# A change to a kernel

A Trainium2 kernel in Tile. Each change is traced through the code before it is run; then its result is given, and at the end why.

## The inputs

From the reference program:

~~~python
D_MODEL = 1024
BATCH = 1
SEQ = 256
DEPTH = 2
GDN_HEADS = 8
GDN_DK = 128
GDN_DV = 128
GDN_QK = GDN_HEADS * GDN_DK
GDN_WIDTH = GDN_HEADS * GDN_DV
GDN_CONV_CH = 2 * GDN_QK + GDN_WIDTH
CONV_WIDTH = 5
CHUNK = 64
DIFF_HEADS = 8
DIFF_DH = 64
DIFF_DV = 2 * DIFF_DH
DIFF_QK = DIFF_HEADS * 2 * DIFF_DH
DIFF_WIDTH = DIFF_HEADS * DIFF_DV
Q_BLOCK = 128
ROPE_THETA = 500000.0
ROPE_DIM = DIFF_DH // 4
EPS = 1e-6
_SEG = (GDN_QK, GDN_QK, GDN_WIDTH, 4 * GDN_HEADS, GDN_WIDTH,
        DIFF_QK, DIFF_QK, DIFF_WIDTH, DIFF_WIDTH, D_MODEL, D_MODEL)
N_IN = sum(_SEG)
SPLIT_IDX = tuple(sum(_SEG[:i + 1]) for i in range(len(_SEG) - 1))
kernel_name = "hybrid_gdn_diffattn_gated_merge_encoder"
_drawn_inputs = setup_inputs
def setup_inputs(seed: int = 0) -> dict:
    key = jax.random.key(seed)
    ks = jax.random.split(key, 16)
    f32 = jnp.float32
    x = jax.random.normal(ks[0], (BATCH, SEQ, D_MODEL), f32)
    positions = (jnp.arange(SEQ, dtype=jnp.int32)[None, :]
                 + jax.random.randint(ks[1], (BATCH, 1), 0, 4096, dtype=jnp.int32))
    norm_w = 1.0 + 0.02 * jax.random.normal(ks[2], (DEPTH, D_MODEL), f32)
    w_in = jax.random.normal(ks[3], (DEPTH, D_MODEL, N_IN), f32) * D_MODEL ** -0.5
    conv_w = jax.random.normal(ks[4], (DEPTH, CONV_WIDTH, GDN_CONV_CH), f32) * CONV_WIDTH ** -0.5
    a_log = jnp.log(jax.random.uniform(ks[5], (DEPTH, 2, GDN_HEADS), f32, 1.0, 16.0))
    dt = jnp.exp(jax.random.uniform(ks[6], (DEPTH, 2, GDN_HEADS), f32, math.log(1e-3), math.log(1e-1)))
    dt_bias = dt + jnp.log(-jnp.expm1(-dt))
    gdn_norm_w = 1.0 + 0.02 * jax.random.normal(ks[7], (DEPTH, GDN_DV), f32)
    diff_lambda = 0.1 * jax.random.normal(ks[8], (DEPTH, 4, DIFF_DH), f32)
    diff_subln_w = 1.0 + 0.02 * jax.random.normal(ks[9], (DEPTH, DIFF_DV), f32)
    w_pa = jax.random.normal(ks[10], (DEPTH, GDN_WIDTH, D_MODEL), f32) * GDN_WIDTH ** -0.5
    w_pb = jax.random.normal(ks[11], (DEPTH, DIFF_WIDTH, D_MODEL), f32) * DIFF_WIDTH ** -0.5
    w_out = jax.random.normal(ks[12], (DEPTH, D_MODEL, D_MODEL), f32) * D_MODEL ** -0.5
    final_norm_w = 1.0 + 0.02 * jax.random.normal(ks[13], (D_MODEL,), f32)
    return {"x": x, "positions": positions, "norm_w": norm_w, "w_in": w_in, "conv_w": conv_w,
            "a_log": a_log, "dt_bias": dt_bias, "gdn_norm_w": gdn_norm_w,
            "diff_lambda": diff_lambda, "diff_subln_w": diff_subln_w, "w_pa": w_pa,
            "w_pb": w_pb, "w_out": w_out, "final_norm_w": final_norm_w}
def setup_inputs(seed=0):
    import zlib
    import numpy as np
    out = dict(_drawn_inputs(seed))
    spreads = {}
    factors = {'norm_w': 2.785,
     'gdn_norm_w': 6.407,
     'diff_lambda': 3.625,
     'diff_subln_w': 8.0,
     'final_norm_w': 2.739}
    for name, (base, spread) in spreads.items():
        noise = np.random.default_rng([zlib.crc32(name.encode()), seed]).standard_normal(out[name].shape)
        drawn = base * np.exp(spread * noise) if base else spread * noise
        out[name] = __import__('jax').numpy.asarray(drawn.astype(out[name].dtype))
    for name, factor in factors.items():
        out[name] = (out[name] * factor).astype(out[name].dtype)
    return out
~~~

## The kernel

This version passes the check below.

~~~python
import math
from contextlib import ExitStack, nullcontext
import concourse.bass as bass
import concourse.tile as tile
from concourse import mybir
from concourse._compat import with_exitstack
F32 = mybir.dt.float32
F32R = mybir.dt.float32r
I32 = mybir.dt.int32
AF = mybir.ActivationFunctionType
ALU = mybir.AluOpType
AX = mybir.AxisListType
PSUM = bass.MemoryType.PSUM
DRAM = bass.MemoryType.DRAM
P = 128
DM = 1024
KT = DM // P
SEQ = 256
NM = SEQ // P
DEPTH = 2
NH = 8
TAPS = 5
DH = 64
RD = 8
EPS = 1e-6
HP = None
WARM = 1
BIG = -1.0e30
INV_FREQ = [
    1.0,
    0.1939227432012558,
    0.03760603070259094,
    0.007292664609849453,
    0.0014142135623842478,
    0.00027424818836152554,
    5.3182957344688475e-05,
    1.0313385246263351e-05,
]
TWO_PI_A = 6.28125
TWO_PI_B = 1.93500518798828125e-3
TWO_PI_C = 2.0 * math.pi - TWO_PI_A - TWO_PI_B
C_QA, C_KA, C_VA, C_AB, C_ZA = 0, 1024, 2048, 3072, 3104
C_QB, C_KB, C_VB, C_ZB, C_GA, C_GB = 4128, 5152, 6176, 7200, 8224, 9248
@with_exitstack
def hybrid_encoder(
    ctx: ExitStack,
    tc: tile.TileContext,
    x: bass.AP,
    positions: bass.AP,
    norm_w: bass.AP,
    w_in: bass.AP,
    conv_w: bass.AP,
    a_log: bass.AP,
    dt_bias: bass.AP,
    gdn_norm_w: bass.AP,
    diff_lambda: bass.AP,
    diff_subln_w: bass.AP,
    w_pa: bass.AP,
    w_pb: bass.AP,
    w_out: bass.AP,
    final_norm_w: bass.AP,
    out: bass.AP,
):
    nc = tc.nc
    V, S, G, T = nc.vector, nc.scalar, nc.gpsimd, nc.tensor
    def pool(name, bufs=1, space=None):
        kw = {} if space is None else {"space": space}
        return ctx.enter_context(tc.tile_pool(name=name, bufs=bufs, **kw))
    const = pool("const")
    wpool = pool("wpool")
    big = pool("big")
    work = pool("work", 2)
    small = pool("small", 2)
    ps_p = pool("ps_p", 4, PSUM)
    ps_c = pool("ps_c", 2, PSUM)
    ps_m = pool("ps_m", 2, PSUM)
    dram = pool("dram", 2, DRAM)
    def bank(name):
        return ps_m.tile([P, 512], F32, tag="m", name=name)
    def banks2(name):
        return [ps_p.tile([P, 512], F32, tag="p", name=f"{name}{i}") for i in range(2)]
    def bank_c(name):
        return ps_c.tile([P, 512], F32, tag="c", name=name)
    def mid(ap, n):
        return ap.unsqueeze(1).to_broadcast([ap.shape[0], n] + list(ap.shape[1:]))
    def last(ap, n):
        return ap.unsqueeze(ap.ndim).to_broadcast(list(ap.shape) + [n])
    mark = {}
    ident = const.tile([P, P], F32, name="ident")
    tri = const.tile([P, 2, P], F32, name="tri")
    G.memset(ident, 1.0)
    G.affine_select(out=ident, in_=ident, compare_op=ALU.is_equal, fill=0.0,
                    base=0, pattern=[[1, P]], channel_multiplier=-1)
    id2 = const.tile([64, 32], F32, name="id2")
    V.tensor_tensor(id2, ident[0:64, 0:32], ident[0:64, 32:64], ALU.add)
    G.memset(tri, 1.0)
    for d, sg in ((0, 1), (1, -1)):
        G.affine_select(out=tri[:, d, :], in_=tri[:, d, :], compare_op=ALU.is_ge,
                        fill=0.0, base=0, pattern=[[sg, P]], channel_multiplier=-sg)
    mhalf = const.tile([P, 16], F32, name="mhalf")
    phalf = const.tile([P, 16], F32, name="phalf")
    G.memset(mhalf, -0.5)
    G.memset(phalf, 0.5)
    pos_i = const.tile([P, NM], I32, name="pos_i")
    with nc.allow_non_contiguous_dma(reason="one position per partition"):
        G.dma_start(out=pos_i, in_=positions.rearrange("o (m p) -> p (o m)", p=P))
    def e4(name, tag):
        return [big.tile([P, NM, 512], F32, tag=tag, name=f"{name}_{i}", bufs=2) for i in range(2)]
    def heads4(ap):
        return ap.rearrange("p (h e) -> p h e", e=P)
    def rsqrt_rows(dst, src, scale, n, power=None):
        pre = small.tile([P, 16], F32, tag="rspre", name="rspre")
        G.tensor_scalar(pre[:, :n], src, scale, EPS, ALU.mult, ALU.add)
        mark["pow"] = G.tensor_tensor(dst, pre[:, :n], (power or mhalf)[:, :n], ALU.pow).ins
    def norm_row(w_row, nm):
        row = work.tile([P, DM], F32, tag="w4c", name=f"wr_{nm}", bufs=3)
        nc.scalar.dma_start(out=row[0:1, :], in_=w_row.unsqueeze(0))
        wb = [bank(f"wb_{nm}{i}") for i in range(2)]
        for i in range(2):
            T.matmul(wb[i], tri[0:1, 0, :], row[0:1, 512 * i : 512 * i + 512], start=True, stop=True)
        return wb
    def norm_weights(w_row, nm):
        wb = work.tile([P, DM], F32, tag="w4c", name=f"wb_{nm}", bufs=3)
        nc.sync.dma_start(out=wb, in_=w_row.partition_broadcast(P))
        return [wb[:, :512], wb[:, 512:]]
    def norm_tiles(nm, m):
        return (work.tile([P, DM], F32, tag="w4c", name=f"h_{nm}{m}", bufs=3),
                small.tile([P, 1], F32, tag="xr", name=f"xr_{nm}{m}"),
                small.tile([P, 2], F32, tag="xss", name=f"xss_{nm}{m}"))
    def norm_factor(xt_, m, h, r, ss, halves_):
        for i in halves_:
            sq = S.activation(h[:, 512 * i : 512 * i + 512], xt_[i][:, m, :], AF.Square,
                              accum_out=ss[:, i : i + 1]).ins
        G.tensor_tensor(r, ss[:, 0:1], ss[:, 1:2], ALU.add)
        rsqrt_rows(r, r, 1.0 / DM, 1)
        return sq
    def normed(xt_, wb, m, nm, after=None):
        h, r, ss = norm_tiles(nm, m)
        sq = norm_factor(xt_, m, h, r, ss, range(2))
        for i in range(2):
            cs = slice(512 * i, 512 * i + 512)
            with behind(after):
                hh = V.scalar_tensor_tensor(h[:, cs], xt_[i][:, m, :], r, wb[i],
                                            ALU.mult, ALU.mult).ins
        mark["norm", m] = sq, hh
        return h
    def split_T(dst, src, m, nm, bank=bank, w=None):
        pt = bank(f"pt_{nm}{m}")
        for j in range(4):
            tr = T.transpose(pt[:, j * P : (j + 1) * P], src[:, j, :], ident).ins
        mark["turn"] = tr
        ptv = pt.rearrange("p (j t) -> p j t", j=4)
        hi = dst[:, 0, :, m * P : (m + 1) * P]
        lo = dst[:, 1, :, m * P : (m + 1) * P]
        if w is None:
            a_ = S.copy(hi, ptv).ins
            mark["split"] = a_, V.tensor_tensor(lo, ptv, hi.bitcast(F32), ALU.subtract).ins
        else:
            S.activation(hi, ptv, AF.Copy, scale=w)
            V.scalar_tensor_tensor(lo, ptv, w, hi.bitcast(F32), ALU.mult, ALU.subtract)
    def pair(nm):
        return [big.tile([P, 2, 4, SEQ], F32R, tag="p8", name=f"{nm}_{i}", bufs=4) for i in range(2)]
    def behind(ins):
        return nullcontext() if ins is None else tc.issue_after(ins)
    def weights(w, c0, n, nm, homes=(None,) * 4, ahead=True, later=None, spare=()):
        for kp in range(4):
            act, dve = (later or {}).get(kp, (None, None))
            with tc.high_priority(offset=HP) if ahead and homes[kp] is None else nullcontext():
                if homes[kp] is not None:
                    hi, lo = homes[kp][:, 0], homes[kp][:, 1]
                else:
                    hi = wpool.tile([P, 2, 512], F32R, tag="hi", name=f"hi_{nm}{kp}", bufs=2)
                    lo = wpool.tile([P, 2, 512], F32R, tag="lo", name=f"lo_{nm}{kp}", bufs=2)
                if kp in spare:
                    raw = work.tile([P, 2, 512], F32, tag="w4a", name=f"raw_{nm}{kp}", bufs=2)
                else:
                    raw = wpool.tile([P, 2, 512], F32, tag="raw", name=f"raw_{nm}{kp}", bufs=3)
                nc.sync.dma_start(
                    out=raw[:, :, :n],
                    in_=w[kp * 256 : (kp + 1) * 256, c0 : c0 + n].rearrange("(k p) c -> p k c", p=P))
                with behind(act):
                    S.copy(hi[:, :, :n], raw[:, :, :n])
                with behind(dve):
                    V.tensor_tensor(lo[:, :, :n], raw[:, :, :n], hi[:, :, :n].bitcast(F32),
                                    ALU.subtract)
            for k in range(2):
                yield 2 * kp + k, hi[:, k, :n], lo[:, k, :n]
    def proj_tm(act, w, c0, n, evac, nm, places=(None,) * 4):
        accs = banks2(f"pp_{nm}")
        for kt, hi, lo in weights(w, c0, n, nm, places):
            for m in range(NM):
                ts_ = slice(m * P, (m + 1) * P)
                o = accs[m][:, :n]
                T.matmul(o, act[kt // 4][:, 0, kt % 4, ts_], hi, start=kt == 0, stop=False)
                T.matmul(o, act[kt // 4][:, 0, kt % 4, ts_], lo, start=False, stop=False)
                mark["proj"] = T.matmul(o, act[kt // 4][:, 1, kt % 4, ts_], hi, start=False,
                                        stop=kt == KT - 1).ins
        for m in range(NM):
            evac(m, accs[m][:, :n])
    def homes(tags, nm):
        for tag, n in tags:
            t_ = big.tile([P, n, 2, 2, 512], F32R, tag=tag, name=f"w{tag}_{nm}")
            for k in range(n):
                yield t_[:, k]
    def proj_by_tile(act, w, c0, evac, nm, places, later=None, turn=None, spare=(), between=None):
        accs = banks2(f"pp_{nm}")
        ws = []
        parts = weights(w, c0, 512, nm, places, ahead=False, later=later, spare=spare)
        if between is None:
            ws.extend(parts)
        for m in range(NM):
            ts_ = slice(m * P, (m + 1) * P)
            o = accs[m]
            for kt in range(KT):
                if len(ws) == kt:
                    if kt == 2:
                        between()
                    ws.append(next(parts))
                hi, lo = ws[kt][1:]
                if kt == 6 and turn and turn(m):
                    mark["proj"] = turn(m)
                ah, al = (act[kt // 4][:, part, kt % 4, ts_] for part in range(2))
                for a_, w_ in ((ah, hi), (ah, lo), (al, hi)):
                    with behind(mark.get("proj")):
                        mark["proj"] = T.matmul(o, a_, w_, start=kt == 0 and a_ is ah and w_ is hi,
                                                stop=kt == KT - 1 and a_ is al).ins
            evac(m, o)
            yield
    def proj_fm(act, w, c0, evac, nm):
        accs = [a.rearrange("p (b t) -> p b t", b=2) for a in banks2(f"pf_{nm}")]
        for kt, hi, lo in weights(w, c0, 512, nm, later=mark.pop("later", None)):
            for b in range(4):
                cs = slice(b * P, (b + 1) * P)
                o = accs[b // 2][:, b % 2, :]
                first = kt == 0 and b % 2 == 0
                done = kt == KT - 1 and b % 2 == 1
                T.matmul(o, hi[:, cs], act[kt // 4][:, 0, kt % 4, :], start=first, stop=False,
                         skip_group_check=True)
                T.matmul(o, hi[:, cs], act[kt // 4][:, 1, kt % 4, :], start=False, stop=False,
                         skip_group_check=True)
                T.matmul(o, lo[:, cs], act[kt // 4][:, 0, kt % 4, :], start=False, stop=done,
                         skip_group_check=True)
        for i in range(2):
            evac(accs[i], 2 * i)
    blk = lambda b: slice(32 * b, 32 * b + 32)
    halves = (slice(0, 64), slice(64, P))
    def silu2(dst, ps):
        S.activation(dst, ps, AF.Tanh, scale=0.5)
        V.scalar_tensor_tensor(dst, dst, 1.0, ps, ALU.add, ALU.mult)
    def srcdst(d, mm):
        return (2 * mm, 2 * mm + 1) if d == 0 else (2 * mm + 1, 2 * mm)
    U_ = big.tile([P, 2, 16, P], F32, name="U_")
    zeros = U_[:, 0, 0:4, :].rearrange("p t i -> p (t i)")
    V.memset(zeros, 0.0)
    idle = bank_c("idle")
    for _ in range(WARM):
        T.matmul(idle, U_[:, 0, 0, :], zeros, start=True, stop=True)
    wb = norm_row(norm_w[0], "n0")
    xt = e4("xt0", "ex")
    xdr = x[0].rearrange("(m p) (i d) -> p i m d", p=P, i=2)
    for m in range(NM):
        for i in range(2):
            nc.sync.dma_start(out=xt[i][:, m, :], in_=xdr[:, i, m, :])
    def prenorm(m, xt_, wb_, l_, after=None):
        h = normed(xt_, wb_, m, f"n{l_}", after)
        for i in range(2):
            split_T(hT[i], heads4(h[:, 512 * i : 512 * i + 512]), m, f"h{l_}{i}", bank_c)
            mark["turn", m, i], mark["split", m, i] = mark["turn"], mark["split"]
    hT = pair("hT0")
    prenorm(0, xt, wb, 0)
    for l in range(DEPTH):
        lam0 = 0.8 - 0.6 * math.exp(-0.3 * l)
        wl = w_in[l]
        vb = e4(f"vb{l}", "ev")
        def evac_v(i):
            def evac(m, ps):
                S.copy(vb[i][:, m, :], ps)
            return evac
        places = list(homes((("A", 1), ("ktm", 1), ("vtm", 1), ("B", 1)), f"vb{l}"))
        later, between = {}, None
        if l == 0:
            def between():
                prenorm(1, xt, wb, 0, mark["split", 0, 1][1])
                for kp in range(1, 4):
                    later[kp] = None, mark["norm", 1][1]
        else:
            later = {0: (None, mark["evac_o", 1, 0]), 1: (mark["norm", 0][0], mark["norm", 0][1]),
                     2: mark["norm", 0], 3: mark["split", 0, 0]}
            mark["later"] = {0: mark["norm", 1], 1: mark["norm", 1]}
        for _ in proj_by_tile(hT, wl, C_VB, evac_v(0), f"vb{l}0", places,
                              later=later, spare=(1, 3), between=between,
                              turn=lambda m: None if m or not l else mark["turn", 1, 0]):
            pass
        if l == 0:
            norms = mark["pow"]
            with tc.issue_after(norms):
                G.memset(U_, 0.0)
            pos_f = const.tile([P, NM], F32, name="pos_f")
            with tc.issue_after(mark["norm", 1][1]):
                V.tensor_copy(pos_f, pos_i)
            freq = const.tile([P, RD], F32, name="freq")
            for i, f in enumerate(INV_FREQ):
                V.memset(freq[:, i : i + 1], f)
            ang = const.tile([P, NM, RD], F32, name="ang")
            for m in range(NM):
                V.tensor_scalar(ang[:, m, :], freq, pos_f[:, m : m + 1], None, ALU.mult)
            turns = const.tile([P, NM, RD], F32, name="turns")
            turns_i = const.tile([P, NM, RD], I32, name="turns_i")
            V.tensor_scalar(turns, ang, 1.0 / (2.0 * math.pi), None, ALU.mult)
            V.tensor_copy(turns_i, turns)
            V.tensor_copy(turns, turns_i)
            for c in (TWO_PI_A, TWO_PI_B, TWO_PI_C):
                V.scalar_tensor_tensor(ang, turns, -c, ang, ALU.mult, ALU.add)
            PI_IN = 3.1415925
            V.tensor_scalar(ang, ang, PI_IN, -PI_IN, ALU.min, ALU.max)
            sin = const.tile([P, NM, RD], F32, name="sin")
            cos = const.tile([P, NM, RD], F32, name="cos")
            ang2 = const.tile([P, NM, RD], F32, name="ang2")
            over = const.tile([P, NM, RD], F32, name="over")
            V.tensor_scalar(ang2, ang, math.pi / 2, None, ALU.add)
            V.tensor_scalar(over, ang2, math.pi, None, ALU.is_gt)
            V.scalar_tensor_tensor(ang2, over, -2.0 * math.pi, ang2, ALU.mult, ALU.add)
            V.tensor_scalar(ang2, ang2, PI_IN, -PI_IN, ALU.min, ALU.max)
        cw_rows = work.tile([TAPS * 24, P], F32, tag="cwr", name=f"cwr{l}", bufs=1)
        nc.sync.dma_start(out=cw_rows, in_=conv_w[l].rearrange("t (b c) -> (t b) c", c=P))
        cw_ps = bank_c(f"cwps{l}")
        T.transpose(cw_ps[:, : TAPS * 24], cw_rows, ident[: TAPS * 24, : TAPS * 24])
        cw = small.tile([P, TAPS, 24], F32, tag="cw", name=f"cw{l}")
        V.tensor_copy(cw.rearrange("p t b -> p (t b)"), cw_ps[:, : TAPS * 24])
        prm = small.tile([P, 2, 16], F32, tag="prm", name=f"prm{l}")
        with tc.issue_after(norms):
            G.dma_start(out=prm[:, 0, :],
                        in_=a_log[l].rearrange("d h -> (d h)").partition_broadcast(P))
        with tc.issue_after(norms):
            G.dma_start(out=prm[:, 1, :],
                        in_=dt_bias[l].rearrange("d h -> (d h)").partition_broadcast(P))
        nega = small.tile([P, 16], F32, tag="nega", name=f"nega{l}")
        S.activation(nega, prm[:, 0, :], AF.Exp)
        V.tensor_scalar(nega, nega, -1.0, None, ALU.mult)
        nw = small.tile([P, 2], F32, tag="nw", name=f"nw{l}")
        with nc.allow_non_contiguous_dma(reason="one weight per partition"):
            with tc.issue_after(norms):
                G.dma_start(out=nw[:, 0:1], in_=gdn_norm_w[l].unsqueeze(1))
            with tc.issue_after(norms):
                G.dma_start(out=nw[:, 1:2], in_=diff_subln_w[l].unsqueeze(1))
        lp = work.tile([P, 4, DH], F32, tag="w2c", name=f"lp{l}", bufs=3)
        with tc.issue_after(norms):
            G.dma_start(out=lp.rearrange("p a b -> p (a b)"),
                        in_=diff_lambda[l].rearrange("a b -> (a b)").partition_broadcast(P))
        lq = work.tile([P, 2, DH], F32, tag="w2c", name=f"lq{l}", bufs=3)
        for i in range(2):
            V.tensor_tensor(lq[:, i, :], lp[:, 2 * i, :], lp[:, 2 * i + 1, :], ALU.mult)
        ls = small.tile([P, 2], F32, tag="ls", name=f"ls{l}")
        V.tensor_reduce(ls, lq, AX.X, ALU.add)
        ls_ = S.activation(ls, ls, AF.Exp).ins
        if l == 0:
            for t_, a_ in ((sin, ang), (cos, ang2)):
                with tc.issue_after(ls_):
                    ls_ = S.activation(t_, a_, AF.Sin).ins
        neglam = small.tile([P, 1], F32, tag="neglam", name=f"neglam{l}")
        V.scalar_tensor_tensor(neglam, ls[:, 1:2], -lam0, ls[:, 0:1], ALU.add, ALU.subtract)
        sqj = work.tile([P, P], F32, tag="sqj", name=f"sqj{l}", bufs=1)
        qkT = [big.tile([P, 2, 4, SEQ], F32, tag="p8", name=f"qkT{l}_{i}", bufs=4) for i in range(2)]
        def qk_part(s_, i):
                def evac_qk(m, ps):
                    st = work.tile([P, 512], F32, tag="w2a", name=f"stg{l}{s_}{i}{m}", bufs=2)
                    S.copy(st, ps)
                    g_ = st.rearrange("p (g e) -> p g e", e=DH)
                    x12 = g_[:, :, 0 : 2 * RD].rearrange("p g (x r) -> p g x r", x=2)
                    both = lambda t_: mid(mid(t_[:, m, :], 2), 8)
                    r4 = small.tile([P, 2, 8, 2, RD], F32, tag="r4", name=f"r4{l}{s_}{i}{m}", bufs=1)
                    V.tensor_tensor(r4[:, 0], x12, both(cos), ALU.mult)
                    V.tensor_tensor(r4[:, 1], x12, both(sin), ALU.mult)
                    V.tensor_tensor(x12[:, :, 0], r4[:, 0, :, 0], r4[:, 1, :, 1], ALU.subtract)
                    V.tensor_tensor(x12[:, :, 1], r4[:, 0, :, 1], r4[:, 1, :, 0], ALU.add)
                    pt = bank(f"qkt{l}{m}{s_}{i}")
                    for b in range(4):
                        T.transpose(pt[:, b * P : (b + 1) * P], st[:, b * P : (b + 1) * P], ident)
                    S.mul(qkT[i][:, s_, :, m * P : (m + 1) * P],
                          pt.rearrange("p (b t) -> p b t", b=4), (DH ** -0.5, 1.0)[s_])
                proj_tm(hT, wl, (C_QB, C_KB)[s_] + 512 * i, 512, evac_qk, f"qk{l}{s_}{i}")
        def vb_part(i):
            proj_tm(hT, wl, C_VB + 512 * i, 512, evac_v(i), f"vb{l}{i}")
        ab = small.tile([P, NM, 32], F32, tag="ab", name=f"ab{l}")
        wab = wpool.tile([P, 2, 512], F32, tag="raw", name=f"wab{l}", bufs=3)
        wab = wab.rearrange("p a b -> p (a b)")[:, : KT * 32].rearrange("p (k c) -> p k c", k=KT)
        nc.sync.dma_start(out=wab, in_=wl[:, C_AB : C_AB + 32].rearrange("(k p) c -> p k c", p=P))
        wabr = wpool.tile([P, 2, 512], F32R, tag="hi", name=f"wabr{l}", bufs=2)
        wabr = wabr.rearrange("p a b -> p (a b)")[:, : KT * 64].rearrange("p (k c) -> p k c", k=KT)
        late = mark["norm", 1] if l else (None, None)
        with behind(late[0]):
            S.copy(wabr[:, :, 0:32], wab)
        with behind(late[1]):
            V.tensor_tensor(wabr[:, :, 32:64], wab, wabr[:, :, 0:32].bitcast(F32), ALU.subtract)
        abp = ps_p.tile([P, 512], F32, tag="p", name=f"abp{l}")
        for kt in range(KT):
            for part in range(2):
                T.matmul(abp[0:64, :SEQ], wabr[:, kt, :], hT[kt // 4][:, part, kt % 4, :],
                         start=kt == 0 and part == 0, stop=kt == KT - 1 and part == 1)
        abT = work.tile([64, SEQ], F32, tag="w2c", name=f"abT{l}", bufs=3)
        S.copy(abT, abp[0:64, :SEQ])
        abq = bank_c(f"abq{l}")
        for m in range(NM):
            T.matmul(abq[:, m * 32 : (m + 1) * 32], abT[:, m * P : (m + 1) * P], id2,
                     start=True, stop=True)
        V.tensor_copy(ab.rearrange("p m c -> p (m c)"), abq[:, :64])
        a_ = small.tile([P, NM, 32], F32, tag="ga_", name=f"ga_{l}")
        V.tensor_scalar(a_[:, :, 0:16], ab[:, :, 0:16], -1.0, None, ALU.mult)
        V.tensor_tensor(a_[:, :, 16:32], ab[:, :, 16:32], mid(prm[:, 1, :], NM), ALU.add)
        e_ = small.tile([P, NM, 40], F32, tag="ge_", name=f"ge_{l}")
        ev = e_[:, :, 0:32]
        V.scalar_tensor_tensor(ev, a_, -1.0, a_, ALU.mult, ALU.min)
        S.activation(ev, ev, AF.Exp)
        V.tensor_scalar(ev, ev, 1.0, None, ALU.add)
        kq = big.tile([P, NH, NM, 2, P], F32, tag="kq", name=f"kq{l}")
        ktm = big.tile([P, NM, NH, P], F32, tag="ktm", name=f"ktm{l}")
        vtm = big.tile([P, NM, NH, P], F32, tag="vtm", name=f"vtm{l}")
        ssk = small.tile([P, NM, NH], F32, tag="ssk", name=f"ssk{l}")
        ssq = small.tile([P, NM, NH], F32, tag="ssq", name=f"ssq{l}")
        nrm = small.tile([P, NM, NH], F32, tag="nrm", name=f"nrm{l}")
        def conv(seg, c_base, slot, g):
            def evac_conv(acc, b0):
                vf = []
                for b in range(2):
                    j4 = b0 + b
                    cb = c_base // P + 4 * g + j4
                    ca = work.tile([P, SEQ], F32, tag="conv", name=f"cv{seg}{l}{g}{j4}", bufs=2)
                    S.activation(ca, acc[:, b, :], AF.Copy, scale=cw[:, 2, cb : cb + 1])
                    for j in (0, 1, 3, 4):
                        sft = j - 2
                        o0, o1 = max(0, -sft), SEQ - max(0, sft)
                        V.scalar_tensor_tensor(ca[:, o0:o1], acc[:, b, o0 + sft : o1 + sft],
                                               cw[:, j, cb : cb + 1], ca[:, o0:o1],
                                               ALU.mult, ALU.add)
                    th = work.tile([P, SEQ], F32, tag="vf", name=f"th{seg}{l}{g}{j4}", bufs=2)
                    S.activation(th, ca, AF.Tanh, scale=0.5)
                    if slot is None:
                        f_ = th.rearrange("p (m t) -> p m t", m=NM)
                    else:
                        f_ = kq[:, 4 * g + j4, :, slot, :]
                    mark["conv"] = V.scalar_tensor_tensor(
                        f_, th.rearrange("p (m t) -> p m t", m=NM), 1.0,
                        ca.rearrange("p (m t) -> p m t", m=NM), ALU.add, ALU.mult).ins
                    vf.append(f_)
                pt = bank_c(f"ct{seg}{l}{g}{b0}")
                ptv = pt.rearrange("p (b m d) -> p b m d", b=2, m=NM)
                for b in range(2):
                    for m in range(NM):
                        T.transpose(ptv[:, b, m, :], vf[b][:, m, :], ident)
                bs = slice(4 * g + b0, 4 * g + b0 + 2)
                if seg == "v":
                    V.tensor_tensor(vtm[:, :, bs, :].rearrange("p m b d -> p b m d"), ptv,
                                    last(nrm[:, :, bs].rearrange("p m b -> p b m"), P), ALU.mult)
                    return
                if seg == "k":
                    S.copy(ktm[:, :, bs, :].rearrange("p m b d -> p b m d"), ptv)
                ss = ssk if seg == "k" else ssq
                for b in range(2):
                    for m in range(NM):
                        hd = 4 * g + b0 + b
                        S.activation(sqj[:, :P], ptv[:, b, m, :], AF.Square,
                                     accum_out=ss[:, m, hd : hd + 1])
            proj_fm(hT, wl, c_base + 512 * g, evac_conv, f"{seg}{l}{g}")
        gdr = dram.tile([NM, 8, 2, P], F32, tag="gdr", name=f"gdr{l}")
        lnc = small.tile([P, 2, NM, NH], F32, tag="lnc", name=f"lnc{l}")
        nE = small.tile([P, 4, NH], F32, tag="nE", name=f"nE{l}")
        E_ = small.tile([P, 4, NH], F32, tag="E_", name=f"E_{l}")
        def log_decays():
            kss = e_[:, :, 32:40]
            V.tensor_scalar(kss, ssk, 4.0 * EPS, None, ALU.add)
            kh = small.tile([P, NM, NH], F32, tag="kh", name=f"kh{l}")
            V.tensor_scalar(kh, kss, 1.0 / 16.0, None, ALU.mult)
            G.tensor_tensor(nrm.rearrange("p m h -> p (m h)"), kh.rearrange("p m h -> p (m h)"),
                            phalf, ALU.pow)
            S.activation(e_, e_, AF.Ln)
            V.scalar_tensor_tensor(ev, a_, 0.0, ev, ALU.max, ALU.add)
            for d in range(2):
                V.scalar_tensor_tensor(lnc[:, d], ev[:, :, d * 8 : d * 8 + 8], -1.0, kss,
                                       ALU.mult, ALU.subtract)
            glog = small.tile([P, NM, 16], F32, tag="glog", name=f"glog{l}")
            V.tensor_tensor(glog, ev[:, :, 16:32], mid(nega, NM), ALU.mult)
            gr_ps = bank_c(f"grps{l}")
            for d in range(2):
                for c in range(NM):
                    dc = 2 * d + c
                    T.matmul(gr_ps[0:8, dc * P : (dc + 1) * P], glog[:, c, d * 8 : d * 8 + 8],
                             tri[:, d, :], start=True, stop=True)
            grow = work.tile([8, 4, P], F32, tag="w2c", name=f"grow{l}", bufs=3)
            V.tensor_copy(grow.rearrange("h c i -> h (c i)"), gr_ps[0:8, :])
            gv = gdr.rearrange("c h d i -> h d c i")
            for d in range(2):
                G.dma_start(out=gv[:, d], in_=grow[:, 2 * d : 2 * d + 2])
            gc_ps = bank_c(f"gcps{l}")
            for dc in range(4):
                T.transpose(gc_ps[:, dc * 8 : dc * 8 + 8], grow[:, dc, :], ident[:8, :8])
            ngc = small.tile([P, 4, NH], F32, tag="ngc", name=f"ngc{l}")
            V.tensor_scalar(ngc, gc_ps[:, :32].rearrange("p (c h) -> p c h", c=4), -1.0, None, ALU.mult)
            S.activation(E_, ngc, AF.Exp, scale=-1.0)
            V.tensor_scalar(nE, E_, -1.0, None, ALU.mult)
            V.tensor_tensor(lnc.rearrange("p d c h -> p (d c) h"), lnc.rearrange("p d c h -> p (d c) h"),
                            ngc, ALU.add)
        A = big.tile([P, 2, NM, 4, P], F32, tag="A", name=f"A{l}")
        B = big.tile([P, NM, NH, 2, P], F32, tag="B", name=f"B{l}")
        kds = small.tile([P, 2, NH], F32, tag="kds", name=f"kds{l}")
        def gram(nm, g, c, slot):
            gp = bank_c(f"{nm}{l}{g}{c}")
            for j4 in range(4):
                kqh = kq[:, 4 * g + j4, c]
                T.matmul(gp[:, j4 * P : (j4 + 1) * P], kqh[:, 0, :], kqh[:, slot, :],
                         start=True, stop=True)
            return heads4(gp)
        def decays(g, c):
            hs4 = slice(4 * g, 4 * g + 4)
            dec = B[:, c, hs4].rearrange("p h d i -> p d h i")
            G.dma_start(out=B[:, c, hs4].rearrange("p h d i -> p (h d i)"),
                        in_=gdr[c, hs4].rearrange("h d i -> (h d i)").partition_broadcast(P))
            end = (P - 1) * (1 - c)
            G.tensor_tensor(kds[:, c, hs4], dec[:, c, :, end], lnc[:, c, c, hs4], ALU.add)
            for d in range(2):
                sg = 1 - 2 * d
                G.affine_select(out=dec[:, d], in_=dec[:, d], compare_op=ALU.is_ge, fill=BIG,
                                base=0, pattern=[[0, 4], [sg, P]], channel_multiplier=-sg)
                for j4 in range(4):
                    h = 4 * g + j4
                    S.activation(dec[:, d, j4, :], dec[:, d, j4, :], AF.Exp,
                                 bias=lnc[:, d, c, h : h + 1])
        def weigh_k(g, c):
            dec = B[:, c, 4 * g : 4 * g + 4].rearrange("p h d i -> p d h i")
            dsum = work.tile([P, 4, P], F32, tag="w2c", name=f"dsum{l}{g}{c}", bufs=3)
            V.tensor_tensor(dsum, dec[:, 0], dec[:, 1], ALU.add)
            V.tensor_tensor(A[:, g, c], gram("kk", g, c, 0), dsum, ALU.mult)
        def weigh_q(g, c):
            bv = B[:, c, 4 * g : 4 * g + 4]
            V.tensor_tensor(bv, gram("kq", g, c, 1).unsqueeze(2).to_broadcast([P, 4, 2, P]), bv, ALU.mult)
        osb = lambda g, c: kq[:, 4 * g : 4 * g + 4, c, 1, :]
        adr = dram.tile([4, 16, 32, 32], F32, tag="adr", name=f"adr{l}")
        udr = dram.tile([2, 4, 2, 16, 32, 32], F32, tag="udr", name=f"udr{l}")
        la, lt, X = (work.tile([P, 32, 32], F32, tag="w4c", name=f"{nm}{l}", bufs=3) for nm in ("la", "lt", "X"))
        tmp = work.tile([P, 256], F32, tag="fstmp", name=f"fstmp{l}", bufs=1)
        def turn_blocks():
            S.activation(kds, kds, AF.Exp)
            Av = A.rearrange("p g c h i -> p (g c h) i")
            for b in range(4):
                G.dma_start(out=adr[b].rearrange("t j i -> j t i"), in_=Av[blk(b), :, blk(b)])
            adv = adr.rearrange("b t j i -> (b t) j i")
            G.dma_start(out=la[0:64], in_=adv)
            G.dma_start(out=lt[64:P], in_=adv)
            G.memset(X, 0.0)
            G.memset(X.rearrange("p c i -> p (c i)")[:, 0:1024:33], 1.0)
        def take_blocks():
            with tc.issue_after(mark["conv"]):
                V.tensor_copy(la[64:P], lt[64:P].rearrange("p j i -> p i j"))
        def substitute(j0, j1):
            for j in range(j0, j1):
                ni, nr = 31 - j, j + 1
                tv = tmp[:, : nr * ni].rearrange("p (c i) -> p c i", c=nr)
                V.tensor_tensor(tv, mid(la[:, j, j + 1 :], nr), last(X[:, :nr, j], ni), ALU.mult)
                V.tensor_tensor(X[:, :nr, j + 1 :], X[:, :nr, j + 1 :], tv, ALU.subtract)
        def spread_blocks():
            V.tensor_copy(lt, X.rearrange("p c i -> p i c"))
            for d in range(2):
                ps_ = slice(64 * d, 64 * d + 64)
                for w, src_ in enumerate((X, lt) if d == 0 else (lt, X)):
                    G.dma_start(out=udr[w, :, :, 8 * d : 8 * d + 8].rearrange("b g t j i -> (b g) (t j i)"),
                                in_=src_[ps_].rearrange("p j i -> p (j i)"))
        tix = lambda d, c, j4: (2 * d + c) * 4 + j4
        flat = lambda ap: ap.rearrange("p b e -> p (b e)")
        every = [(c, j4) for c in range(NM) for j4 in range(4)]
        def in_step(*gens):
            gens = list(gens)
            while gens:
                gens = [g_ for g_ in gens if next(g_, True) is None]
        def merges(g):
            U = U_[:, g]
            T64 = work.tile([P, 16, 64], F32, tag="w4c", name=f"T64{l}{g}", bufs=3)
            G.memset(T64[blk(0), 0:8, 32:64], 0.0)
            G.memset(T64[blk(3), 8:16, 0:32], 0.0)
            for b in range(4):
                co = 32 * (b % 2)
                (nc.sync if g else G).dma_start(out=T64[blk(b), :, co : co + 32],
                            in_=udr[1, b, g].rearrange("t j i -> j t i"))
            yield
            for b in range(4 if g == 0 else 0):
                nc.sync.dma_start(out=U_[blk(b), :, :, blk(b)].rearrange("j g t i -> j (g t) i"),
                            in_=udr[0, b].rearrange("g t j i -> j (g t) i"))
            yield
            v4 = lambda ap: ap.rearrange("p (c h i) -> p c h i", c=NM, h=4)
            y64p = v4(bank_c(f"y64p{l}{g}")[:, :256])
            y64 = work.tile([P, NM, 4, 32], F32, tag="w2c", name=f"y64{l}{g}", bufs=3)
            order = [(c, j4, mm, d) for c, j4 in every for mm in range(2) for d in range(2)]
            order.sort(key=lambda k: k != (0, 0, 1, 1))
            first = mark["proj"] if g == 0 else None
            for n_, (c, j4, mm, d) in enumerate(order):
                b0, b1 = srcdst(d, mm)
                co = 32 * (b0 % 2)
                with behind(first):
                    mm_ = T.matmul(y64p[blk(b1), c, j4, :], A[blk(b0), g, c, j4, blk(b1)],
                                   T64[blk(b0), tix(d, c, j4), co : co + 32], start=True, stop=True)
                if n_ == 0:
                    first = mm_.ins
            S.copy(y64, y64p)
            yield
            zt64 = v4(bank_c(f"zt64{l}{g}")[:, :256])
            z64 = v4(bank_c(f"z64{l}{g}")[:, :256])
            for c, j4 in every:
                for mm in range(2):
                    for d in range(2):
                        b0, b1 = srcdst(d, mm)
                        T.matmul(zt64[blk(b0), c, j4, :], y64[blk(b1), c, j4, :],
                                 U[blk(b1), tix(d, c, j4), blk(b1)], start=True, stop=True)
            for c, j4 in every:
                for d in range(2):
                    b0, b1 = srcdst(d, d)
                    T.matmul(z64[blk(b1), c, j4, :], U[blk(b1), tix(d, c, j4), blk(b1)],
                             y64[blk(b1), c, j4, :], start=True, stop=True)
            for d in range(2):
                td = slice(8 * d, 8 * d + 8)
                fl = lambda z, b: z[blk(b)].rearrange("p c h i -> p (c h) i")
                for mm in range(2):
                    b0, b1 = srcdst(d, mm)
                    S.mul(U[blk(b0), td, blk(b1)], fl(zt64, b0), -1.0)
                b0, b1 = srcdst(d, d)
                co = 32 * (b0 % 2)
                S.mul(T64[blk(b1), td, co : co + 32], fl(z64, b1), -1.0)
            yield
            y128p = v4(bank_c(f"y128p{l}{g}"))
            y128 = work.tile([P, NM, 4, 64], F32, tag="w2c", name=f"y128{l}{g}", bufs=3)
            for c, j4 in every:
                for d in range(2):
                    ha, hb = halves[d], halves[1 - d]
                    T.matmul(y128p[hb, c, j4, :], A[ha, g, c, j4, hb], T64[ha, tix(d, c, j4), :],
                             start=True, stop=True)
            S.copy(y128, y128p)
            yield
            zt128 = v4(bank_c(f"zt128{l}{g}"))
            for c, j4 in every:
                for d in range(2):
                    ha, hb = halves[d], halves[1 - d]
                    T.matmul(zt128[ha, c, j4, :], y128[hb, c, j4, :], U[hb, tix(d, c, j4), hb],
                             start=True, stop=True)
            for d in range(2):
                ha, hb = halves[d], halves[1 - d]
                S.mul(U[ha, 8 * d : 8 * d + 8, hb], zt128[ha].rearrange("p c h i -> p (c h) i"), -1.0)
            yield
        def chunks(g):
            U = U_[:, g]
            h0 = 4 * g
            hs4 = slice(h0, h0 + 4)
            def four(nm, lhs, rhs):
                ps = bank_c(f"{nm}{l}{g}")
                for j4 in range(4):
                    T.matmul(ps[:, j4 * P : (j4 + 1) * P], lhs(j4), rhs(j4), start=True, stop=True)
                return ps
            y1 = [A[:, g, d] for d in range(2)]
            st = [ktm[:, d, hs4, :] for d in range(2)]
            y2 = [vtm[:, 1 - d, hs4, :] for d in range(2)]
            for d in range(2):
                ps = four(f"y1p{d}", lambda j: U[:, tix(d, d, j), :], lambda j: vtm[:, d, h0 + j, :])
                S.copy(flat(y1[d]), ps)
            yield
            for d in range(2):
                G.tensor_tensor(st[d], st[d], last(kds[:, d, hs4], P), ALU.mult)
                ps = four(f"sp{d}", lambda j: st[d][:, j, :], lambda j: y1[d][:, j, :])
                S.copy(flat(st[d]), ps)
            yield
            for d in range(2):
                cs = 1 - d
                ps = four(f"ks{d}", lambda j: kq[:, h0 + j, cs, 0, :], lambda j: st[d][:, j, :])
                for j4 in range(4):
                    V.scalar_tensor_tensor(y2[d][:, j4, :], ps[:, j4 * P : (j4 + 1) * P],
                                           nE[:, 2 * d + cs, h0 + j4 : h0 + j4 + 1],
                                           y2[d][:, j4, :], ALU.mult, ALU.add)
            yield
            for d in range(2):
                cs = 1 - d
                ps = four(f"y2p{d}", lambda j: U[:, tix(d, cs, j), :], lambda j: y2[d][:, j, :])
                S.copy(flat(y2[d]), ps)
                ps = four(f"qs{d}", lambda j: kq[:, h0 + j, cs, 1, :], lambda j: st[d][:, j, :])
                for j4 in range(4):
                    S.activation(osb(g, cs)[:, j4, :], ps[:, j4 * P : (j4 + 1) * P], AF.Copy,
                                 scale=E_[:, 2 * d + cs, h0 + j4 : h0 + j4 + 1])
            yield
            for c in range(NM):
                po = bank_c(f"po{l}{g}{c}")
                for j4 in range(4):
                    for d in range(2):
                        yy = y1[d] if d == c else y2[d]
                        T.matmul(po[:, j4 * P : (j4 + 1) * P], B[:, c, h0 + j4, d, :], yy[:, j4, :],
                                 start=d == 0, stop=d == 1)
                V.tensor_tensor(osb(g, c), heads4(po), osb(g, c), ALU.add)
            yield
        s_all = small.tile([P, NH, 2, NM], F32, tag="s_all", name=f"s_all{l}")
        ssb = small.tile([P, NM, NH], F32, tag="ssb", name=f"ssb{l}")
        ob = e4(f"ob{l}", "eo")
        def head(h):
            es = work.tile([P, 2, NM, SEQ], F32, tag="w4a", name=f"es{l}{h}", bufs=2)
            mx = small.tile([P, 2, NM], F32, tag="mx", name=f"mx{l}{h}")
            sp = banks2(f"sc{l}{h}")
            for qt in range(NM):
                for n in (1, 0):
                    rows = slice(64 * n, 64 * n + 64)
                    with nullcontext() if n else tc.high_priority(offset=HP):
                        mm = T.matmul(sp[n][:, qt * SEQ : (qt + 1) * SEQ],
                                      qkT[h // 4][rows, 0, h % 4, qt * P : (qt + 1) * P],
                                      qkT[h // 4][rows, 1, h % 4, :], start=True, stop=True)
                    if qt or not n:
                        tc.keep_in_program_order(mm)
            for n in range(2):
                spv = sp[n].rearrange("p (q k) -> p q k", q=NM)
                V.tensor_reduce(mx[:, n, :], spv, AX.X, ALU.max, negate=True)
                for qt in range(NM):
                    S.activation(es[:, n, qt, :], spv[:, qt, :], AF.Exp, bias=mx[:, n, qt : qt + 1],
                                 accum_out=s_all[:, h, n, qt : qt + 1])
            cc = small.tile([P, NM], F32, tag="cc", name=f"cc{l}{h}")
            V.reciprocal(cc, s_all[:, h, 1, :])
            V.scalar_tensor_tensor(cc, s_all[:, h, 0, :], neglam, cc, ALU.mult, ALU.mult)
            ap_ = bank(f"at{l}{h}")
            aT = work.tile([P, NM, SEQ], F32, tag="w2a", name=f"aT{l}{h}", bufs=2)
            for qt in range(NM):
                V.scalar_tensor_tensor(es[:, 0, qt, :], es[:, 1, qt, :], cc[:, qt : qt + 1],
                                       es[:, 0, qt, :], ALU.mult, ALU.add)
                for kt in range(NM):
                    T.transpose(ap_[:, kt * SEQ + qt * P : kt * SEQ + (qt + 1) * P],
                                es[:, 0, qt, kt * P : (kt + 1) * P], ident)
            S.copy(aT.rearrange("p k q -> p (k q)"), ap_)
            op_ = bank(f"av{l}{h}")
            for qt in range(NM):
                for kt in range(NM):
                    T.matmul(op_[:, qt * P : (qt + 1) * P], aT[:, kt, qt * P : (qt + 1) * P],
                             vb[h // 4][:, kt, h % 4 * P : h % 4 * P + P], start=kt == 0, stop=kt == NM - 1)
            oh = ob[h // 4][:, :, h % 4 * P : h % 4 * P + P]
            S.copy(oh, op_[:, :SEQ].rearrange("p (q e) -> p q e", q=NM))
            for qt in range(NM):
                S.activation(sqj[:, :P], oh[:, qt, :], AF.Square, accum_out=ssb[:, qt, h : h + 1])
        zb = e4(f"zb{l}", "ex")
        za = [work.tile([P, NM, 512], F32, tag="w4c", name=f"za{l}_{i}", bufs=3) for i in range(2)]
        def z_part(z, c_base, nm, i):
            def evac_z(m, ps):
                silu2(z[i][:, m, :], ps)
            proj_tm(hT, wl, c_base + 512 * i, 512, evac_z, f"{nm}{l}{i}")
        conv("k", C_KA, 0, 0)
        conv("k", C_KA, 0, 1)
        vb_part(1)
        log_decays()
        conv("q", C_QA, 1, 0)
        qk_part(0, 0)
        decays(0, 0)
        weigh_k(0, 0)
        decays(0, 1)
        weigh_k(0, 1)
        decays(1, 0)
        weigh_k(1, 0)
        decays(1, 1)
        weigh_k(1, 1)
        turn_blocks()
        weigh_q(0, 0)
        weigh_q(0, 1)
        conv("q", C_QA, 1, 1)
        take_blocks()
        qk_part(0, 1)
        weigh_q(1, 0)
        weigh_q(1, 1)
        substitute(0, 31)
        spread_blocks()
        conv("v", C_VA, None, 0)
        qk_part(1, 0)
        conv("v", C_VA, None, 1)
        qk_part(1, 1)
        head(0)
        z_part(zb, C_ZB, "zb", 0)
        head(1)
        z_part(zb, C_ZB, "zb", 1)
        head(2)
        head(3)
        z_part(za, C_ZA, "za", 0)
        in_step(merges(0), merges(1))
        head(4)
        head(5)
        in_step(chunks(0), chunks(1))
        z_part(za, C_ZA, "za", 1)
        head(6)
        head(7)
        r0 = small.tile([P, NM, NH], F32, tag="r0", name=f"r0{l}")
        V.reciprocal(r0, s_all[:, :, 0, :].rearrange("p h q -> p q h"))
        rb = small.tile([P, NM, NH], F32, tag="rb", name=f"rb{l}")
        V.tensor_tensor(ssb, ssb, r0, ALU.mult)
        V.tensor_tensor(ssb, ssb, r0, ALU.mult)
        rsqrt_rows(rb.rearrange("p q h -> p (q h)"), ssb.rearrange("p q h -> p (q h)"), 1.0 / P, 16)
        V.scalar_tensor_tensor(rb, rb, 0.5 * (1.0 - lam0), r0, ALU.mult, ALU.mult)
        def gated(o_, z_, r_, nw_, yT, nm):
            for i in range(2):
                for m in range(NM):
                    zv, ov = heads4(z_[i][:, m, :]), o_(i, m)
                    for j in range(4):
                        V.scalar_tensor_tensor(ov[:, j, :], ov[:, j, :],
                                               r_[:, m, 4 * i + j : 4 * i + j + 1],
                                               zv[:, j, :], ALU.mult, ALU.mult)
                    split_T(yT[i], ov, m, f"{nm}{i}", w=nw_)
        ybT = pair(f"ybT{l}")
        gated(lambda i, m: heads4(ob[i][:, m, :]), zb, rb, nw[:, 1:2], ybT, f"yb{l}")
        def gate(c_base, nm, tag):
            gt = e4(nm, tag)
            for i in range(2):
                def evac_g(m, ps, i=i):
                    S.activation(gt[i][:, m, :], ps, AF.Tanh, scale=0.5)
                proj_tm(hT, wl, c_base + 512 * i, 512, evac_g, f"{nm}{i}")
            return gt
        def branch(yT, w_, gt, nm):
            for i in range(2):
                def evac_p(m, ps, i=i):
                    gs = gt[i][:, m, :]
                    V.scalar_tensor_tensor(gs, gs, 1.0, ps, ALU.add, ALU.mult)
                proj_tm(yT, w_, 512 * i, 512, evac_p, f"{nm}{i}")
        gtb = gate(C_GB, f"gb{l}", "ev")
        branch(ybT, w_pb[l], gtb, f"pb{l}")
        gta = gate(C_GA, f"ga{l}", "eo")
        rq2 = small.tile([P, NM, NH], F32, tag="rq2", name=f"rq2{l}")
        rq = small.tile([P, NM, NH], F32, tag="rq", name=f"rq{l}")
        V.tensor_scalar(rq2, ssq, 0.25 * P, EPS * P, ALU.mult, ALU.add)
        G.tensor_tensor(rq.rearrange("p c h -> p (c h)"), rq2.rearrange("p c h -> p (c h)"),
                        mhalf, ALU.pow)
        V.tensor_tensor(rq2, rq, rq, ALU.mult)
        sso = small.tile([P, NM, NH], F32, tag="sso", name=f"sso{l}")
        for m in range(NM):
            for h in range(NH):
                S.activation(sqj[:, :P], osb(h // 4, m)[:, h % 4, :], AF.Square,
                             accum_out=sso[:, m, h : h + 1])
        V.tensor_tensor(sso, sso, rq2, ALU.mult)
        ro = small.tile([P, NM, NH], F32, tag="ro", name=f"ro{l}")
        rsqrt_rows(ro.rearrange("p c h -> p (c h)"), sso.rearrange("p c h -> p (c h)"), 1.0 / P, 16)
        V.scalar_tensor_tensor(ro, ro, 0.5, rq, ALU.mult, ALU.mult)
        yaT = pair(f"yaT{l}")
        gated(osb, za, ro, nw[:, 0:1], yaT, f"ya{l}")
        branch(yaT, w_pa[l], gta, f"pa{l}")
        mT = pair(f"mT{l}")
        for i in range(2):
            for m in range(NM):
                V.tensor_tensor(gta[i][:, m, :], gta[i][:, m, :], gtb[i][:, m, :], ALU.add)
                split_T(mT[i], heads4(gta[i][:, m, :]), m, f"mg{l}{i}")
        xt = e4(f"xt{l + 1}", "ex")
        for i in range(2):
            nc.sync.dma_start(out=xt[i], in_=xdr[:, i])
        def evac_o(i):
            def evac(m, ps):
                xs = xt[i][:, m, :]
                mark["evac_o", i, m] = V.scalar_tensor_tensor(xs, ps, 0.5, xs, ALU.mult, ALU.add).ins
            return evac
        proj_tm(mT, w_out[l], 0, 512, evac_o(0), f"o{l}0",
                [None, None] + list(homes((("ktm", 1), ("vtm", 1)), f"o{l}0")))
        more = l + 1 < DEPTH
        wb = norm_weights(norm_w[l + 1] if more else final_norm_w, f"n{l + 1}")
        o_last = proj_by_tile(mT, w_out[l], 512, evac_o(1), f"o{l}1",
                              list(homes((("kq", 2), ("B", 2)), f"o{l}1")), spare=(1, 3),
                              turn=lambda m: mark["turn", 0, 0] if m and more else None)
        outs = []
        for m in range(NM if not more else 0):
            outs.append(norm_tiles("nf", m))
            h, r, ss = outs[m]
            S.activation(h[:, 512:], xt[0][:, m, :], AF.Square, accum_out=ss[:, 0:1])
            V.tensor_tensor(h[:, :512], xt[0][:, m, :], wb[0], ALU.mult)
        if more:
            hT = pair(f"hT{l + 1}")
            xdr = dram.tile([P, 2, NM, 512], F32, tag="xdr", name=f"xdr{l}")
        for m, _ in enumerate(o_last):
            if more:
                prenorm(m, xt, wb, l + 1)
            else:
                h, r, ss = outs[m]
                hv = h.rearrange("p (i d) -> p i d", i=2)
                norm_factor(xt, m, h, r, ss, (1,))
                S.activation(hv[:, 0], hv[:, 0], AF.Copy, scale=r)
                V.scalar_tensor_tensor(hv[:, 1], xt[1][:, m, :], r, wb[1], ALU.mult, ALU.mult)
                for i in range(2):
                    nc.sync.dma_start(out=out[0, m * P : (m + 1) * P, 512 * i : 512 * i + 512],
                                      in_=hv[:, i])
        if more:
            for i in range(2):
                with behind(mark["pow"] if i else None):
                    G.dma_start(out=xdr[:, i], in_=xt[i])
_INS = ["x", "positions", "norm_w", "w_in", "conv_w", "a_log", "dt_bias", "gdn_norm_w",
        "diff_lambda", "diff_subln_w", "w_pa", "w_pb", "w_out", "final_norm_w"]
def kernel(**inputs):
    import numpy as _np
    import concourse.bacc as _bacc
    from concourse.bass_utils import run_bass_kernel_spmd as _run
    nc = _bacc.Bacc("TRN2", target_bir_lowering=False, num_devices=1)
    arrays, args = {}, []
    for name in _INS:
        a = _np.ascontiguousarray(inputs[name])
        arrays[f"in_{name}_dram"] = a
        args.append(nc.dram_tensor(f"in_{name}_dram", a.shape, mybir.dt.from_np(a.dtype),
                                   kind="ExternalInput").ap())
    args.append(nc.dram_tensor("out_0_dram", (1, SEQ, DM), F32, kind="ExternalOutput").ap())
    with tile.TileContext(nc, schedule_with_timeline_sim=True) as tc:
        hybrid_encoder(tc, *args)
    r = _run(nc, [arrays], core_ids=[0])
    return r.results[0]["out_0_dram"]
~~~

## The check

Each version is built for the chip and then run in the instruction-level simulator with its race detector on. The run must end, and the outputs must be finite and agree with the reference within bounds. A version can fail by a data race, a semaphore race, a deadlock, NaN or inf, wrong values, a read of memory that it has not written, or a refusal by the build. The simulator fills memory that was never written with NaN and refuses most reads of bytes that still belong to an earlier tile. Tile gives a tile its slot at its first write; tiles of one tag take their slots in the order in which the code first writes them, while other ready work may be reordered; a deadlock over slots is found when the kernel is built. The race detector takes semaphore waits and drains, with what follows from them, as order. Queue order serves between TensorE's matmuls and transposes, except in the row-tile case below; on another engine it does not order a compute instruction's write after an earlier compute instruction's read, whatever the distance. It also counts as data races, when nothing orders them, two engines on one PSUM bank and 32-partition quadrant, reads included; two matmuls from different row tiles of one tiling mode into one bank and quadrant; and two Pool instructions in which different Q7 cores both read or both write the same 16 partitions, the cores being counted from each operand's start partition. A wait on an engine's compute instruction covers its earlier compute instructions. Most reads of SBUF or PSUM bytes last written under another tensor's name are refused, padding included.

## Change 1, to the kernel above

~~~diff
--- before.py
+++ after.py
@@ -186,8 +186,20 @@
             for k in range(2):
                 yield 2 * kp + k, hi[:, k, :n], lo[:, k, :n]
     def proj_tm(act, w, c0, n, evac, nm, places=(None,) * 4):
+        by_rows = nm[:2] in ("zb", "gb")
         accs = banks2(f"pp_{nm}")
+        if by_rows:
+            accs += banks2(f"pr_{nm}")
         for kt, hi, lo in weights(w, c0, n, nm, places):
+            if by_rows:
+                for part, w_ in ((0, hi), (0, lo), (1, hi)):
+                    for m in range(NM):
+                        for r, rows in enumerate(halves):
+                            mark["proj"] = T.matmul(
+                                accs[2 * r + m][:, :n], act[kt // 4][rows, part, kt % 4, m * P : (m + 1) * P],
+                                w_[rows], start=kt == 0 and part == 0 and w_ is hi,
+                                stop=kt == KT - 1 and part == 1).ins
+                continue
             for m in range(NM):
                 ts_ = slice(m * P, (m + 1) * P)
                 o = accs[m][:, :n]
@@ -196,6 +208,10 @@
                 mark["proj"] = T.matmul(o, act[kt // 4][:, 1, kt % 4, ts_], hi, start=False,
                                         stop=kt == KT - 1).ins
         for m in range(NM):
+            if by_rows:
+                half = work.tile([P, 512], F32, tag="w2c", name=f"hf_{nm}{m}", bufs=3)
+                S.copy(half, accs[2 + m])
+                V.tensor_tensor(accs[m], accs[m], half, ALU.add)
             evac(m, accs[m][:, :n])
     def homes(tags, nm):
         for tag, n in tags:
~~~

### Trace

1. The diff, hunk by hunk.
- Hunk 1, `proj_tm` head: adds `by_rows = nm[:2] in ("zb", "gb")` and two more PSUM tiles of tag "p" (`ps_p`, 4 slots), so `accs` has four banks.
- Hunk 1, loop: for those calls each matmul becomes two K=64 matmuls on `halves` (partitions 0:64 and 64:128) into `accs[2 * r + m]`.
- Hunk 2: adds `half` (pool `work`, tag "w2c", bufs=3, [128, 512] fp32), a ScalarE copy from `accs[2 + m]` and an in-place VectorE add into `accs[m]` before `evac`.

2. Which calls change? `z_part(zb, C_ZB, "zb", i)` passes `f"{nm}{l}{i}"`, giving "zb00", "zb01", "zb10", "zb11". `gate(C_GB, f"gb{l}", "ev")` gives "gb00" to "gb11". The names "za", "ga", "pb", "vb", "qk", "o" do not match. Eight calls change, all with n = 512. `halves` is assigned in the enclosing function before the first call runs.

3. Banks by hand. The map of (m, r) is (0,0) to `accs[0]`, (0,1) to `accs[2]`, (1,0) to `accs[1]`, (1,1) to `accs[3]`. Each [128, 512] fp32 tile is one whole 2 KiB bank.
Do two row tiles meet in one bank within a call? Row tile 0 writes only `accs[0]` and `accs[1]`, row tile 64 only `accs[2]` and `accs[3]`. The four tiles are live together, so they hold four different slots; `accs[2 * r + m]` closes this.

4. Do row tiles meet in one bank across calls, through slot reuse? A slot freed by `accs[2 + m]` has `S.copy(half, accs[2 + m])` as last access. That copy waits on the last matmul into the bank, and the next tile's first matmul waits on the release after the copy: a semaphore chain. For `accs[m]` the chain runs through the add and `evac`.
The other users of tag "p" in K=64 form are `sp[n]` in `head`: each is read by `V.tensor_reduce` and the `AF.Exp` activations before release, so a by_rows matmul taking that slot is ordered behind them. The `merges` matmuls use `ps_c` banks, which are different banks.

5. Accumulation flags. Trip kt=0: the first tuple (0, hi) gives `part == 0 and w_ is hi` true, so all four banks get start=True once. The second tuple (0, lo) fails `w_ is hi`; the third has part=1. Trip kt=3: no start, no stop. Trip kt=7: the third tuple gives stop=True once per bank. Each bank gets 8 × 3 = 24 matmuls.
The Trainium skill's page "PSUM — Partial Sum Buffer" says a first matmul clears written-bits only for its own bank and quadrants. The four interleaved groups sit in four banks, so none clears another.

6. Values. Terms per kt are act_hi·w_hi, act_hi·w_lo, act_lo·w_hi, the same three as the old loop. The stationary operand is `act[kt // 4][rows, part, kt % 4, m*128:(m+1)*128]`, shape [64, 128]; the moving one is `w_[rows]`, a slice of `hi[:, k, :n]`, shape [64, 512]. Both use the same rows, so partition p of the activations still meets weight row p. The sum `accs[m] + accs[2 + m]` is the full contraction for token tile m; only the fp32 summation order differs.

7. Matmul legality. The Trainium skill's page "TensorE: Matmul & The Clock Gate" requires the tile row to match both operands' start partition, at 0/32/64/96, and the column to match the output's start. Here the operand starts are 0 or 64 and the output starts at 0 with 128 partitions and 512 columns. The operands are float32r; whether float32r is accepted in a 64-row tile the Trainium skill does not say, and the printed K=64 matmuls of `head` are plain fp32. This remains open as a build risk, with no line showing a refusal.

8. The add. `V.tensor_tensor(accs[m], accs[m], half, ALU.add)` has one PSUM input and one SBUF input, within the limit of one PSUM tensor input, and writes a 4-byte dtype to PSUM. Output and input overlap exactly. `half` is written whole by `S.copy` before this read. VectorE on `accs[m]` and ScalarE on `accs[2 + m]` are on different banks. The following `silu2` reads `ps` on ScalarE, then VectorE reads `dst` and `ps` after the activation through the `dst` dependency. No matmul writes `accs[m]` after the add, so the written-bits play no part. On VectorE, the previous trip's `scalar_tensor_tensor` touches `accs[0]` and `zb`, not `accs[1]` or the second `half`.

9. Slots of tag "p": can four at once deadlock? Program order is `head(0)`, zb0, `head(1)`, zb1, `head(2)`. Zb0 needs all four slots, so `sp[0]`, `sp[1]` of `head(0)` and the two banks of `qk_part(1, 1)` must be released. Their readers need `es` ("w4a"), `mx`, `s_all` and `st` ("w2a"), whose earlier tiles need `ps_m` banks, all requested earlier in the code than zb0's tiles.
Can later tiles take a slot first? Tiles of one tag are first written in code order, so `sp` of `head(1)` come after `accs[0]`, `accs[2]`, `accs[1]`, `accs[3]`. `head(1)` then waits for zb0's evacuation, which needs `half`, the weights and `zb[0]`, none produced by `head(1)`. The `high_priority` and `keep_in_program_order` matmuls of `head` can only be placed once a slot is free, and that depends on earlier code alone.
Weights: "hi"/"lo" have 2 slots; kp=2 waits for the matmuls of kp=0, which wait only for banks freed by earlier code. No cycle forms.

10. Slots of tag "w2c". Before zb0 the tag holds `lp`, `lq`, `abT`, `grow` and four `dsum`, each with its last reader earlier in the code. Zb0 and zb1 add four `half` tiles, each released by its add. `y64` and `y128` of `merges` come afterwards and wait at most on those adds. The gb calls follow `chunks` and `head(7)`, when `y128` has been read. At most one `half` must be live at a time against three slots.
Size: `half` is 512 × 4 = 2048 bytes; `dsum` is 4 × 128 × 4 = 2048 bytes, so the tag does not grow. PSUM stays at 4 + 2 + 2 = 8 banks.

11. `zb` first write. `zb = e4(..., "ex")` needs the `xt` slots, released after `prenorm` and the `xdr` store, both earlier in the code. Neither release depends on tag "p" tiles of later code.

12. `mark["proj"]` is read by `merges(0)` and `proj_by_tile`. At `merges(0)` the last writer is `z_part(za, C_ZA, "za", 0)`, on the unchanged path; at `o_last` it is the "o" projection. The by_rows assignment is overwritten before either read.

13. Weighing. No fault follows from the printed lines. The riskiest new access is the pair of row-tile matmuls running concurrently, closed by `accs[2 * r + m][:, :n]`, which gives each row tile its own banks, and by the evacuation reads that order slot reuse. The residual risks are a refusal of float32r in a 64-row tile and a slot deadlock from holding all four "p" slots, neither shown by the code. The version is expected to pass.

Verdict before the run: it passes the check (chance of passing: 77 in 100).

### Result

The version passed the check. It also gave the right result on a Trainium2 chip.

## Why change 1 passed

A near version failed with a data race:

~~~text
PsumBankConflict: PSUM bank conflict (core 0): PE WRITE(pp_zb000_2147) and the earlier PE WRITE(pp_zb000_2147) both use PSUM bank 2, partitions 0-31, and nothing orders them: the earlier instruction is PE instruction #1013 and engine PE is only synchronized with PE instructions through #1006. PSUM collision: two Tensor Engine matmuls from different row tiles (stationary operands at SBUF partitions 0 and 64, tiling mode 64x128) write the same PSUM bank quadrant (partitions 0-127 and 0-127) without ordering. The PE array runs different row tiles of one tiling mode concurrently; on trn2 this is NRT error 1004 (PSUM_COLLISION) at 4 or more fp32 columns per matmul and silently wrong sums at 1-2 c [cut]
~~~

From that version to this one:

~~~diff
--- before.py
+++ after.py
@@ -187,23 +187,16 @@
                 yield 2 * kp + k, hi[:, k, :n], lo[:, k, :n]
     def proj_tm(act, w, c0, n, evac, nm, places=(None,) * 4):
+        by_rows = nm[:2] in ("zb", "gb")
         accs = banks2(f"pp_{nm}")
+        if by_rows:
+            accs += banks2(f"pr_{nm}")
         for kt, hi, lo in weights(w, c0, n, nm, places):
-            if nm[:2] in ("zb", "gb"):
+            if by_rows:
                 for part, w_ in ((0, hi), (0, lo), (1, hi)):
-                    for m, r in ((0, 0), (1, 1), (1, 0), (0, 1)):
-                        rows = halves[r]
-                        mark["proj"] = T.matmul(
-                            accs[m][:, :n], act[kt // 4][rows, part, kt % 4, m * P : (m + 1) * P], w_[rows],
-                            start=kt == 0 and part == 0 and w_ is hi and m == r,
-                            stop=kt == KT - 1 and part == 1 and m != r).ins
-                continue
-            if nm[:2] == "--":
-                for m in range(NM):
-                    for part, w_ in ((0, hi), (0, lo), (1, hi)):
-                        for cols in halves:
+                    for m in range(NM):
+                        for r, rows in enumerate(halves):
                             mark["proj"] = T.matmul(
-                                accs[m][cols, :n],
-                                act[kt // 4][:, part, kt % 4, m * P + cols.start : m * P + cols.stop], w_,
-                                start=kt == 0 and part == 0 and w_ is hi,
+                                accs[2 * r + m][:, :n], act[kt // 4][rows, part, kt % 4, m * P : (m + 1) * P],
+                                w_[rows], start=kt == 0 and part == 0 and w_ is hi,
                                 stop=kt == KT - 1 and part == 1).ins
                 continue
@@ -216,4 +209,8 @@
                                         stop=kt == KT - 1).ins
         for m in range(NM):
+            if by_rows:
+                half = work.tile([P, 512], F32, tag="w2c", name=f"hf_{nm}{m}", bufs=3)
+                S.copy(half, accs[2 + m])
+                V.tensor_tensor(accs[m], accs[m], half, ALU.add)
             evac(m, accs[m][:, :n])
     def homes(tags, nm):
~~~

The weakest place was the concurrent K=64 matmuls from row tiles 0 and 64. The deciding rule comes from the message, and the Trainium skill's page "PSUM — Partial Sum Buffer" agrees: two TensorE writes from different row tiles of one tiling mode into one bank and quadrant collide, and queue order does not separate them.

The near version wrote both `halves[r]` into `accs[m][:, :n]`. The message names `pp_zb000_2147`, which is `accs[0]` of call "zb00", in bank 2, with stationary operands at partitions 0 and 64. PE instruction #1013 lay beyond the synchronised point #1006. The pair is likely the (0, 0) and (0, 1) entries of `((0, 0), (1, 1), (1, 0), (0, 1))`. That version on a chip: not run.

This version adds `accs += banks2(f"pr_{nm}")` and writes `accs[2 * r + m]`. Row tile 0 owns `accs[0]` and `accs[1]`, row tile 64 owns `accs[2]` and `accs[3]`, and the four live tiles fill the 4 slots of `ps_p`. Each bank has its own start flag and 8 × 3 = 24 matmuls. `S.copy(half, accs[2 + m])` and the add into `accs[m]` rebuild the sum, and these reads order the reuse of each slot. The unchanged path shares `accs[m]` safely because its matmuls span all 128 rows, a single row tile.

The trace in hindsight. One clause of step 10 is too narrow: tag "w2c" has three slots and `merges` writes four tiles of it, so the second `y128` also waits for the release of an earlier `y64` or `y128`, not only on the adds; this wait was there before the change. Step 3 decided it: `accs[2 * r + m]` gives each row tile its own banks, and step 4 closed slot reuse through the evacuation reads. The counts hold on recount: eight changed calls, 24 matmuls per bank, 2048 bytes for `half`, 8 banks.

Step 7 left float32r in a 64-row tile open; the build accepted it and the chip gave the right result. Step 9 rested in part on how `high_priority` and `keep_in_program_order` place instructions, which is not printed; the build found no slot deadlock with all four "p" slots held.

To carry over. When a change splits a matmul's contraction into row tiles (operands starting at partitions 0 and 64), map each tile to its PSUM bank and check that no bank and quadrant takes unordered writes from two row tiles. Then check that the pool has slots for the extra banks at once.
